# A change to a kernel

A Trainium2 kernel in Tile for eight cores. Each change is traced through the code before it is run; then its result is given, and at the end why.

## The inputs

From the reference program:

~~~python
D_MODEL = 1024
BATCH = 1
SEQ = 512
DEPTH = 2
N_A_LAYERS = DEPTH // 2
N_B_LAYERS = DEPTH - N_A_LAYERS
GDN_HEADS = 8
GDN_DK = 128
GDN_DV = 128
GDN_QK_WIDTH = GDN_HEADS * GDN_DK
GDN_V_WIDTH = GDN_HEADS * GDN_DV
GDN_CONV = 4
GDN_CHUNK = 64
GDN_IN_WIDTH = 2 * GDN_QK_WIDTH + 2 * GDN_V_WIDTH + 2 * GDN_HEADS
FOX_HEADS = 16
FOX_HD = 64
FOX_WIDTH = FOX_HEADS * FOX_HD
FOX_QBLOCK = 128
KV_WIDTH = 2 * FOX_WIDTH + FOX_HEADS
D_FF = int(math.ceil(8 * D_MODEL / 3 / 256) * 256)
RMS_EPS = 1e-6
kernel_name = "yoco_gdn_fox_hybrid"
_drawn_inputs = setup_float32
def setup_float32(seed: int = 0) -> dict:
    key = jax.random.key(0)
    ks = jax.random.split(key, 20)
    f32 = jnp.float32
    def w(k, shape, fan_in):
        return jax.random.normal(k, shape, f32) * (fan_in ** -0.5)
    def gain(k, shape):
        return 1.0 + 0.1 * jax.random.normal(k, shape, f32)
    x = jax.random.normal(ks[0], (BATCH, SEQ, D_MODEL), f32)
    a_init = jax.random.uniform(ks[9], (N_A_LAYERS, GDN_HEADS), f32, 1.0, 16.0)
    dt = jnp.exp(jax.random.uniform(ks[10], (N_A_LAYERS, GDN_HEADS), f32, math.log(1e-3), math.log(0.1)))
    return {
        "x": x,
        "pre_mix_norm": gain(ks[1], (DEPTH, D_MODEL)),
        "post_mix_norm": gain(ks[2], (DEPTH, D_MODEL)),
        "pre_ffn_norm": gain(ks[3], (DEPTH, D_MODEL)),
        "post_ffn_norm": gain(ks[4], (DEPTH, D_MODEL)),
        "w_ffn_in": w(ks[5], (DEPTH, D_MODEL, 2 * D_FF), D_MODEL),
        "w_ffn_out": w(ks[6], (DEPTH, D_FF, D_MODEL), D_FF),
        "gdn_w_in": w(ks[7], (N_A_LAYERS, D_MODEL, GDN_IN_WIDTH), D_MODEL),
        "gdn_conv": w(ks[8], (N_A_LAYERS, GDN_CONV, 2 * GDN_QK_WIDTH + GDN_V_WIDTH), GDN_CONV),
        "gdn_a_log": jnp.log(a_init),
        "gdn_dt_bias": dt + jnp.log(-jnp.expm1(-dt)),
        "gdn_out_norm": gain(ks[11], (N_A_LAYERS, GDN_DV)),
        "gdn_w_out": w(ks[12], (N_A_LAYERS, GDN_V_WIDTH, D_MODEL), GDN_V_WIDTH),
        "kv_norm": gain(ks[13], (D_MODEL,)),
        "w_kv": w(ks[14], (D_MODEL, KV_WIDTH), D_MODEL),
        "b_forget": 2.0 + 0.5 * jax.random.normal(ks[15], (FOX_HEADS,), f32),
        "fox_w_q": w(ks[16], (N_B_LAYERS, D_MODEL, FOX_WIDTH), D_MODEL),
        "fox_w_o": w(ks[17], (N_B_LAYERS, FOX_WIDTH, D_MODEL), FOX_WIDTH),
    }
def setup_float32(seed=0):
    import zlib
    import numpy as np
    out = dict(_drawn_inputs(seed))
    spreads = {}
    factors = {}
    for name, (base, spread) in spreads.items():
        noise = np.random.default_rng([zlib.crc32(name.encode()), seed]).standard_normal(out[name].shape)
        drawn = base * np.exp(spread * noise) if base else spread * noise
        out[name] = __import__('jax').numpy.asarray(drawn.astype(out[name].dtype))
    for name, factor in factors.items():
        out[name] = (out[name] * factor).astype(out[name].dtype)
    return out
def setup_inputs():
    return {k: jnp.asarray(v).astype(jnp.bfloat16) for k, v in setup_float32(0).items()}
~~~

## The kernel

This version passes the check below. Parts that the changes do not touch are left out, as marked.

~~~python
import math
import ml_dtypes
import numpy as np
import concourse.bass as bass
from concourse import mybir
CORES = [list(range(8))]
ALU = mybir.AluOpType
DepClass = mybir.DependencyClass
ACTF = mybir.ActivationFunctionType
AX = mybir.AxisListType.X
BF = mybir.dt.bfloat16
F32 = mybir.dt.float32
EPS = 1e-6
NEG = -1e30
LEVELS = [1, 2, 4, 8, 16, 32, 64]
FT = [(0, 128), (128, 128), (256, 96)]
def input_shard_spec():
    eight = ("core_a", "core_b", "hbm")
    return {
        "w_ffn_out": (None, eight, None),
        "gdn_a_log": (None, eight),
        "gdn_dt_bias": (None, eight),
        "b_forget": (eight,),
    }
# ... lines 25 to 34 left out
def kernel(tc, ins, outs):
    nc = tc.nc
    out = outs[0]
    PE, V, S, G, Q = nc.tensor, nc.vector, nc.scalar, nc.gpsimd, nc.sync
# ... lines 39 to 41 left out
    NB = cb_np.shape[1]
    with tc.sbuf_pool(name="sb", bufs=1) as pool, tc.sbuf_pool(name="wk", bufs=2) as work, tc.sbuf_pool(name="one", bufs=1) as one, tc.psum_pool(name="pa", bufs=4) as pa, tc.psum_pool(name="pb", bufs=4) as pb:
        def sb(name, shape, dt=BF):
            return pool.tile(shape, dt, name=name)
        def wk(tag, shape, dt=BF):
            return work.tile(shape, dt, name=tag, tag=tag)
        turn = [0]
        def bank(which=None, bf=False):
            if which is None:
                which = turn[0]
                turn[0] ^= 1
            shape, dt = ([128, 1024], BF) if bf else ([128, 512], F32)
            return (pb.tile(shape, dt, name="psb", tag="psb") if which else pa.tile(shape, dt, name="psa", tag="psa"))
        def bankb(which=None):
            return bank(which, True)
        xs = wk("hg", [128, 4, 1024])
        for b in range(4):
            Q.dma_start(out=xs[:, b, :], in_=ins["x"][0][b * 128:(b + 1) * 128])
        identt = sb("identt", [128, 128])
        S.dma_start(out=identt[:], in_=id_d[:, :])
        ident = identt[:]
        rows = sb("rows", [128, 128])
        S.dma_start(out=rows[0:16], in_=ins["pre_mix_norm"][:, :].rearrange("l (k p) -> (l k) p", p=128))
        pid = Q.partition_id()
        win = ins["gdn_w_in"][0].rearrange("(k p) c -> p k c", p=128)
        wqkvz = sb("wqkvz", [128, 8, 512])
        def load_w(j):
            Q.dma_start(out=wqkvz[:, :, j * 128:(j + 1) * 128], in_=win[:, :, bass.ds(pid * 128 + j * 1024, 128)])
        wba = sb("wba", [128, 8, 2])
        load_w(1)
        for j in range(2):
            Q.dma_start(out=wba[:, :, j:j + 1], in_=win[:, :, bass.ds(pid + 4096 + 8 * j, 1)])
        gsc = sb("gsc", [128, 2])
        Q.dma_start(out=gsc[:, 0:1], in_=ins["gdn_a_log"][:, :].partition_broadcast(128).rearrange("q a b -> q (a b)"))
        Q.dma_start(out=gsc[:, 1:2], in_=ins["gdn_dt_bias"][:, :].partition_broadcast(128).rearrange("q a b -> q (a b)"))
        rowc = sb("rowc", [16, 128])
        for j in (1, 0, 2):
            Q.dma_start(out=rowc[4 * j:4 * j + 4, :], in_=ins["gdn_conv"][0][:, bass.ds(pid * 128 + j * 1024, 128)])
        Q.dma_start(out=rowc[12:13], in_=ins["gdn_out_norm"][:, :])
        cb = sb("cb", [128, NB])
        Q.dma_start(out=cb[:], in_=cb_d[:, :])
        maskA = cb[:, 0:128]
        maskB = cb[:, 128:256]
        lmask = [cb[:, 256 + 64 * i:320 + 64 * i] for i in range(7)]
        o1 = 256 + 64 * 7
        m1t = cb[:, o1:o1 + 64]
        trib = cb[:, o1 + 64:o1 + 192]
        for j in (0, 2, 3):
            load_w(j)
        for i, nm in enumerate(["post_mix_norm", "pre_ffn_norm", "post_ffn_norm"]):
            Q.dma_start(out=rows[16 * i + 16:16 * i + 32], in_=ins[nm][:, :].rearrange("l (k p) -> (l k) p", p=128))
        Q.dma_start(out=rows[64:72], in_=ins["kv_norm"][:].rearrange("(k p) -> k p", p=128))
        bfg = sb("bfg", [128, 2])
        Q.dma_start(out=bfg[:], in_=ins["b_forget"][:].partition_broadcast(128))
        xq = sb("xq", [64, 1024])
        Q.dma_start(out=xq[:], in_=ins["x"][0][bass.ds(pid * 64, 64)])
        wout = one.tile([128, 8, 1024], BF, name="wout", tag="wo")
        Q.dma_start(out=wout[:], in_=ins["gdn_w_out"][0].rearrange("(k p) c -> p k c", p=128))
# ... lines 100 to 120 left out
        def order(after, before, cls=DepClass.NoSync):
            tc.add_manual_dep(after.ins, before.ins.name, mybir.DependencyInfo(cls, mybir.DependencyReason.DATA), reason="order")
        acts, tables = [], []
        def act(*a, **kw):
            i = S.activation(*a, **kw)
            if tables:
                order(i, tables[-1])
            acts.append(i)
            return i
        def table(name):
            t = S.preload_act_table_set(name)
            for i in acts:
                order(t, i)
            if tables:
                order(t, tables[-1])
            acts.clear()
            tables.append(t)
        LNEXP, SILU = "natural_log_exp_and_others", "silu_and_others"
# ... lines 139 to 142 left out
        eps = epst[:, 0:1]
        onesb_t = sb("onesb", [128, 128])
        V.memset(onesb_t[:], 1.0)
        onesb = onesb_t[:]
# ... lines 147 to 149 left out
        cpad = sb("cpad", [128, 3, 515])
        V.memset(cpad[:, :, 0:3], 0.0)
        normf = sb("normf", [128, 72], F32)
        def nbc(i):
            return normf[:, i * 8:i * 8 + 8].unsqueeze(2).to_broadcast([128, 8, 64])
        PRE_MIX, POST_MIX, PRE_FFN, POST_FFN, KVN = 0, 2, 4, 6, 8
        def v3(t):
            return t[:].rearrange("p (k t) -> p k t", k=8)
        def ch(i):
            return slice(i * 128, (i + 1) * 128)
        def all_gather(dst, src, pattern="R p k t -> S p k (R t)"):
            with tc.collective(replica_groups=CORES, shared_outs=[dst], sems=1) as cc:
                (s,) = cc.sems
                inc = cc.remote_dma_broadcast_einops(dst, src, remote_sem=s, repeat=pattern)
                cc.wait_inc(s, inc, acquire=[dst])
        def all_to_all(dst, src):
            with tc.collective(replica_groups=CORES, shared_outs=[dst], sems=1) as cc:
                (s,) = cc.sems
                inc = cc.remote_dma_broadcast_einops(dst, src, remote_sem=s, rearrange="R p S f -> S p R f")
                cc.wait_inc(s, inc, acquire=[dst])
        def tok3(ap):
            return ap.rearrange("p (r t) -> p r t", r=8)
        def half(t, s, which):
            return t.rearrange("p (n two s) -> p n two s", two=2, s=s)[:, :, which, :]
        def ns(ap, s):
            return ap.rearrange("p (n s) -> p n s", s=s)
        def bc128(c):
            return c.to_broadcast([128, 128])
        def colb(c):
            return c.unsqueeze(2).to_broadcast([128, 4, 128])
        zz = sb("zz", [128, 512])
# ... lines 181 to 185 left out
        def warm(n):
            for _ in range(n):
                w_ = bank(1)
                PE.matmul(w_[:], zz[:, 0:128], zz[:], start=True, stop=True)
        manual = tc.manual_schedule(engines={mybir.EngineType.PE, mybir.EngineType.Activation, mybir.EngineType.DVE})
        manual.__enter__()
        junk = [one.tile([128, 512], BF, name="junk%d" % i, tag="fs%d" % (3 + i)) for i in range(2)]
        hA = wk("hg", [128, 8, 512])
        ssx = sb("ssx", [128, 4, 4], F32)
        identft = sb("identf", [128, 128], F32)
        identf = identft[:]
        V.tensor_copy(identf, ident)
        T = [sb("T%d" % i, [128, 256]) for i in range(2)]
        X = [sb("X%d" % i, [128, 256]) for i in range(2)]
        def stats(b):
            act(junk[0][:], xs[:, b, 0:512], ACTF.Square, accum_out=ssx[:, 0, b:b + 1])
            V.tensor_tensor_reduce(junk[1][:], xs[:, b, 512:1024], xs[:, b, 512:1024], 1.0, 0.0, ALU.mult, ALU.add, ssx[:, 1, b:b + 1])
        def xpose(hf, tps):
            for b in (2 * hf, 2 * hf + 1):
                for k in range(8):
                    c0 = (k % 4) * 256 + (b % 2) * 128
                    PE.transpose(tps[k // 4][:, c0:c0 + 128], xs[:, b, ch(k)], ident)
        def evac(hf, tps):
            for k in (0, 5, 1, 6, 2, 7, 3, 4):
                src = tps[k // 4][:, (k % 4) * 256:(k % 4) * 256 + 256]
                dst = hA[:, k, hf * 256:hf * 256 + 256]
                if k < 5:
                    V.tensor_scalar(dst, src, normf[:, k:k + 1], None, ALU.mult)
                else:
                    act(dst, src, ACTF.Copy, scale=normf[:, k:k + 1])
        warm(5)
        nps = bankb(1)
        PE.transpose(nps[:, 0:16], rows[0:16, :], ident[0:16, 0:16])
        stats(0)
        V.tensor_copy(normf[:, 0:16], nps[:, 0:16])
        tps0 = [bankb(0) for _ in range(2)]
        xpose(0, tps0)
        stats(1)
        evac(0, tps0)
        tps1 = [bankb(0) for _ in range(2)]
        xpose(1, tps1)
        evac(1, tps1)
        stats(2)
        stats(3)
        rr = ssx[:, 2, :]
        V.tensor_tensor(rr, ssx[:, 0, :], ssx[:, 1, :], ALU.add)
        act(rr, rr, ACTF.Ln, bias=eps, scale=1.0 / 1024)
        act(rr, rr, ACTF.Exp, scale=-0.5)
        def proj(j, which):
            p_ = bank(which)
            def mms(ks):
                for k in ks:
                    PE.matmul(p_[:], wqkvz[:, k, ch(j)], hA[:, k, :], start=(k == 0), stop=(k == 7))
            return p_, mms
        kproj, kmm = proj(1, 0)
        kmm(range(8))
        cps_ = bankb(1)
        PE.transpose(cps_[:, 0:13], rowc[0:13, :], ident[0:13, 0:13])
        ctf = sb("ctf", [128, 13], F32)
        V.tensor_copy(ctf[:], cps_[:, 0:13])
        onf = ctf[:, 12:13]
        cdiag = sb("cdiag", [128, 12, 128])
        for j in (4, 5, 6, 7):
            V.tensor_scalar(cdiag[:, j, :], ident, ctf[:, j:j + 1], None, ALU.mult)
        for j in (0, 1, 2, 3, 8, 9, 10, 11):
            G.tensor_scalar(cdiag[:, j, :], ident, ctf[:, j:j + 1], None, ALU.mult)
        ba = bank(1)
        for j in range(4):
            for k in range(8):
                PE.matmul(ba[:, 2 * j:2 * j + 2], hA[:, k, ch(j)], wba[:, k, :], start=(k == 0), stop=(k == 7))
        qproj, qmm = proj(0, 1)
        qmm(range(4))
        rsp = bank(0)
        for i in range(4):
            PE.matmul(rsp[:, ch(i)], bc128(rr[:, i:i + 1]), identf, start=True, stop=True)
        rsb = sb("rsb", [128, 512], F32)
        act(rsb[:], rsp[:], ACTF.Copy)
        qmm(range(4, 8))
        gsf = sb("gsf", [128, 4], F32)
        V.tensor_copy(gsf[:, 0:2], gsc[:])
        act(gsf[:, 2:3], gsf[:, 0:1], ACTF.Exp)
        nega, dtb = gsf[:, 2:3], gsf[:, 1:2]
        bav = ba[:, 0:8].rearrange("p (j c) -> p c j", c=2)
        sm = sb("sm", [128, 18, 4], F32)
        vv = sm[:, 0:2, :]
        sp2 = sm[:, 2:4, :]
        spb, spa = sm[:, 2, :], sm[:, 3, :]
        g, lnb, beta, nG, eG, ekd, egl, be, Gc, Gb = [sm[:, i, :] for i in range(6, 16)]
        V.tensor_tensor(vv, bav, rr.unsqueeze(1).to_broadcast([128, 2, 4]), ALU.mult)
        V.tensor_scalar(vv[:, 0, :], vv[:, 0, :], -1.0, None, ALU.mult)
        V.tensor_scalar(vv[:, 1, :], vv[:, 1, :], dtb, None, ALU.add)
        act(sp2, vv, ACTF.Abs)
        act(sp2, sp2, ACTF.Exp, scale=-1.0)
        act(sp2, sp2, ACTF.Ln, bias=1.0)
        V.tensor_tensor(cpad[:, 1, 3:515], kproj[:], rsb[:], ALU.mult)
        trif = sb("trif", [128, 128], F32)
        V.tensor_copy(trif[:], trib)
        tri = trif[:]
        V.scalar_tensor_tensor(sp2, vv, 0.0, sp2, ALU.max, ALU.add)
        V.tensor_scalar(g, spa, nega, -1.0, ALU.mult, ALU.mult)
        V.tensor_scalar(lnb, spb, -1.0, None, ALU.mult)
        def conv(j, which):
            p_ = bank(which)
            for i in range(4):
                PE.matmul(p_[:], cdiag[:, 4 * j + i, :], cpad[:, j, i:i + 512], start=(i == 0), stop=(i == 3))
            return p_
        sg_ = {}
        def sig1(src, n):
            sg_[n] = (wk("sg_e", [128, 512], F32), wk("sg_s", [128, 512]))
            act(sg_[n][0][:], src, ACTF.Exp, scale=-1.0)
        def sig2(n):
            act(sg_[n][0][:], sg_[n][0][:], ACTF.Ln, bias=1.0)
        def sig3(n):
            act(sg_[n][1][:], sg_[n][0][:], ACTF.Exp, scale=-1.0)
            return sg_[n][1]
        convk = conv(1, 0)
        gps = bank(1)
        PE.matmul(gps[:, 0:4], tri, g, start=True, stop=True)
        PE.matmul(gps[:, 4:8], onesf, g, start=True, stop=True)
        V.tensor_tensor(Gb, gps[:, 0:4], lnb, ALU.add)
        V.tensor_scalar(nG, gps[:, 0:4], -1.0, None, ALU.mult)
        V.tensor_copy(Gc, gps[:, 0:4])
        V.tensor_tensor(ekd, gps[:, 4:8], nG, ALU.add)
        sig1(convk[:], "k")
        sig2("k")
        growb = bank(0)
        for i in range(4):
            PE.matmul(growb[:, ch(i)], bc128(Gb[:, i:i + 1]), identf, start=True, stop=False)
            PE.matmul(growb[:, ch(i)], ident, maskB, start=False, stop=True)
        sgk = sig3("k")
        ck = sb("cv1", [128, 512])
        V.tensor_tensor(ck[:], convk[:], sgk[:], ALU.mult)
        sqk = wk("sq", [128, 512])
        V.tensor_tensor(sqk[:], ck[:], ck[:], ALU.mult)
        g3 = bank(1)
        for i in range(4):
            PE.matmul(g3[:, ch(i)], bc128(Gc[:, i:i + 1]), identf, start=True, stop=False)
            PE.matmul(g3[:, ch(i)], ident, maskB, start=False, stop=True)
        decTb = sb("decTb", [128, 512])
        for i in range(4):
            act(decTb[:, ch(i)], growb[:, ch(i)], ACTF.Exp, bias=nG[:, i:i + 1])
        vproj, vmm = proj(2, 1)
        vmm(range(0, 4))
        V.tensor_tensor(cpad[:, 0, 3:515], qproj[:], rsb[:], ALU.mult)
        for i in range(2):
            for t in (T, X):
                V.tensor_copy(t[i][:].rearrange("p (i c) -> p i c", i=2), ident.unsqueeze(1).to_broadcast([128, 2, 128]))
        kn = bank(0)
        PE.matmul(kn[:], onesb, sqk[:], start=True, stop=True)
        vmm(range(4, 8))
        lnr = wk("lnr", [128, 512], F32)
        act(lnr[:], kn[:], ACTF.Ln, bias=eps)
        rnk = wk("rn", [128, 512])
        act(rnk[:], lnr[:], ACTF.Exp, scale=-0.5)
        kT = sb("kT", [128, 512])
        V.tensor_tensor(kT[:], ck[:], rnk[:], ALU.mult)
        convq = conv(0, 1)
        kkp = bank(0)
        for i in range(4):
            PE.matmul(kkp[:, ch(i)], kT[:, ch(i)], kT[:, ch(i)], start=True, stop=True)
        U = sb("U", [128, 512])
        for g2 in range(2):
            gs = slice(256 * g2, 256 * g2 + 256)
            V.tensor_tensor(U[:, gs], kkp[:, gs], decTb[:, gs], ALU.mult)
        V.tensor_tensor(cpad[:, 2, 3:515], vproj[:], rsb[:], ALU.mult)
        wps = {}
        def stepA_pe(li, j):
            s = LEVELS[li]
            wp = wps[j] = bank(0)
            for i in range(2):
                r_ = half(ident if s == 1 else T[j][:, ch(i)], s, 0)
                PE.matmul(ns(wp[:, i * 64:(i + 1) * 64], s), U[:, ch(2 * j + i)], r_, start=True, stop=True)
        def stepA_dve(li, j):
            s = LEVELS[li]
            wp = wps[j]
            if s == 1:
                w1 = wk("w1", [128, 128])
                V.tensor_tensor(w1[:].rearrange("p (i c) -> p i c", i=2), wp[:, 0:128].rearrange("p (i c) -> p i c", i=2),
                                lmask[0].unsqueeze(1).to_broadcast([128, 2, 64]), ALU.mult)
                V.tensor_tensor(half(T[j][:], 1, 0), half(T[j][:], 1, 0), w1[:].unsqueeze(2), ALU.add)
                return
            V.tensor_tensor(half(Ws[j][li - 1][:], s, 0).rearrange("p (i n) s -> p i n s", i=2), wp[:, 0:128].rearrange("p (i n s) -> p i n s", i=2, s=s),
                            ns(lmask[li], s).unsqueeze(1).to_broadcast([128, 2, 64 // s, s]), ALU.mult)
        def stepX1(j):
            x1 = wk("x1", [128, 128])
            V.tensor_tensor(x1[:].rearrange("p (i c) -> p i c", i=2), half(U[:, 256 * j:256 * j + 256], 1, 1).rearrange("p (i n) o -> p i (n o)", i=2),
                            m1t.unsqueeze(1).to_broadcast([128, 2, 64]), ALU.mult)
            V.tensor_tensor(half(X[j][:], 1, 1), half(X[j][:], 1, 1), x1[:].unsqueeze(2), ALU.add)
# ... lines 374 to 387 left out
        kd = sb("kd", [128, 4, 128])
        decT = sb("decT", [128, 512])
        eGr = sb("eGr", [128, 512])
        zs = sb("zs", [128, 512])
        gz = sb("gz", [128, 512])
        cq = sb("cv0", [128, 512])
        vT = sb("cv2", [128, 512])
        qT = sb("qT", [128, 512])
        qd = sb("qd", [128, 512])
        aqk = sb("aqk", [128, 512])
        h = {}
        def f_smalls():
            act(eG, gps[:, 0:4], ACTF.Exp)
            act(egl, gps[:, 4:8], ACTF.Exp)
            act(beta, lnb, ACTF.Exp)
            act(ekd, ekd, ACTF.Exp)
            act(be, Gb, ACTF.Exp)
        def f_grow2():
            grow2 = bank(1)
            for i in range(4):
                PE.matmul(grow2[:, ch(i)], bc128(Gc[:, i:i + 1]), identf, start=True, stop=True)
            act(eGr[:], grow2[:], ACTF.Exp)
            G.tensor_tensor(qd[:], qT[:], eGr[:], ALU.mult)
        def f_dec():
            for i in range(4):
                act(decT[:, ch(i)], g3[:, ch(i)], ACTF.Exp, bias=nG[:, i:i + 1])
        def f_qmul():
            V.tensor_tensor(cq[:], convq[:], sg_["q"][1][:], ALU.mult)
            h["sqq"] = wk("sq", [128, 512])
            G.tensor_tensor(h["sqq"][:], cq[:], cq[:], ALU.mult)
        def f_qn():
            h["qn"] = bank(1)
            PE.matmul(h["qn"][:], onesb, h["sqq"][:], start=True, stop=True)
        def f_qln():
            h["lnq"] = wk("lnr", [128, 512], F32)
            act(h["lnq"][:], h["qn"][:], ACTF.Ln, bias=eps)
        def f_qex():
            h["rnq"] = wk("rn", [128, 512])
            act(h["rnq"][:], h["lnq"][:], ACTF.Exp, scale=-0.5, bias=epst[:, 1:2])
        def f_qT():
            V.tensor_tensor(qT[:], cq[:], h["rnq"][:], ALU.mult)
        def f_qk():
            h["qk"] = bank(1)
            for i in range(4):
                PE.matmul(h["qk"][:, ch(i)], kT[:, ch(i)], qT[:, ch(i)], start=True, stop=True)
        def f_aqk():
            V.tensor_tensor(aqk[:], h["qk"][:], decT[:], ALU.mult)
        def f_ktp():
            h["ktp"] = bankb(1)
            for i in range(4):
                PE.transpose(h["ktp"][:, ch(i)], kT[:, ch(i)], ident)
        def k3():
            return h["ktp"][:, 0:512].rearrange("p (i d) -> p i d", i=4)
        def f_rhsk():
            for i in range(4):
                act(rhs[:, i, 0:128], h["ktp"][:, ch(i)], ACTF.Copy, scale=be[:, i:i + 1])
        def f_kd():
            for i in range(4):
                act(kd[:, i, :], h["ktp"][:, ch(i)], ACTF.Copy, scale=ekd[:, i:i + 1])
        def f_cv(a, b):
            def f():
                if a == 0:
                    h["cv"] = bank(1)
                for i in range(a, b):
                    PE.matmul(h["cv"][:], cdiag[:, 8 + i, :], cpad[:, 2, i:i + 512], start=(i == 0), stop=(i == 3))
            return f
        def f_vmul():
            V.tensor_tensor(vT[:], h["cv"][:], sg_["v"][1][:], ALU.mult)
        def f_vtp():
            h["vtp"] = bankb(1)
            for i in range(4):
                PE.transpose(h["vtp"][:, ch(i)], vT[:, ch(i)], ident)
        def f_rhsv():
            V.tensor_tensor(rhs[:, :, 128:256], h["vtp"][:, 0:512].rearrange("p (i d) -> p i d", i=4), colb(beta), ALU.mult)
        def f_z(a, b):
            def f():
                if a == 0:
                    h["z"] = proj(3, 1)
                h["z"][1](range(a, b))
            return f
        def f_zs():
            V.tensor_tensor(zs[:], h["z"][0][:], rsb[:], ALU.mult)
        def f_gz():
            G.tensor_tensor(gz[:], zs[:], sg_["z"][1][:], ALU.mult)
        mid = {
            (0, 0): [lambda: sig1(convq[:], "q"), lambda: sig2("q")],
            (0, 1): [lambda: sig3("q"), f_qmul],
            (1, 0): [f_smalls],
            (1, 1): [lambda: sig1(h["cv"][:], "v")],
            (2, 0): [lambda: sig2("v")],
            (2, 1): [f_qln],
            (3, 0): [f_qex],
            (3, 1): [f_qT],
            (4, 0): [lambda: sig3("v"), f_vmul],
            (4, 1): [f_zs],
            (5, 0): [f_aqk],
            (5, 1): [f_rhsv],
        }
        pe_at = {
            (0, 1): [f_cv(0, 2)],
            (1, 0): [f_cv(2, 4)],
            (1, 1): [f_ktp],
            (2, 0): [f_qn, f_z(0, 1)],
            (2, 1): [f_z(1, 3)],
            (3, 0): [f_z(3, 5)],
            (3, 1): [f_z(5, 6)],
            (4, 0): [f_qk, f_z(6, 7)],
            (4, 1): [f_z(7, 8), f_vtp],
            (5, 0): [f_grow2],
        }
        late = {
            (1, 1): [f_dec],
            (2, 1): [f_rhsk],
            (3, 1): [f_kd],
            (5, 0): [lambda: sig1(zs[:], "z")],
            (5, 1): [lambda: sig2("z")],
            (6, 0): [lambda: sig3("z"), f_gz],
        }
        mid[(4, 1)] = []
        mid[(5, 0)] = [f_zs, f_aqk]
        def run(tab, key):
            for f in tab.get(key, []):
                f()
        stepA_pe(0, 0)
        stepA_pe(0, 1)
        stepA_dve(0, 0)
        run(mid, (0, 0))
        stepX1(0)
        run(pe_at, (0, 0))
        stepA_pe(1, 0)
        stepA_dve(0, 1)
        run(mid, (0, 1))
        stepX1(1)
        run(pe_at, (0, 1))
        for li in range(1, 7):
            for j in range(2):
                stepA_dve(li, j)
                if j == 0:
                    stepA_pe(li, 1)
                elif li < 6:
                    stepA_pe(li + 1, 0)
                run(mid, (li, j))
                stepB(li, j)
                run(pe_at, (li, j))
                run(late, (li, j))
        wu = sb("wu", [128, 4, 256])
        MT = sb("MT", [128, 2, 128])
# ... lines 535 to 553 left out
        def mt(j):
            c = 1 + j
            mp = bank(0)
            PE.matmul(mp[:, 0:128], wu[:, c, 0:128], kd[:, c, :], start=True, stop=True)
            V.scalar_tensor_tensor(MT[:, j, :], ident, egl[:, c:c + 1], mp[:, 0:128], ALU.mult, ALU.subtract)
        def qeff(lo, hi):
            qp = bank(0)
            for i in range(lo, hi):
                PE.matmul(qp[:, ch(i)], wu[:, i, 0:128], aqk[:, ch(i)], start=True, stop=True)
            V.tensor_tensor(qe[:, 128 * lo:128 * hi], qd[:, 128 * lo:128 * hi], qp[:, 128 * lo:128 * hi], ALU.subtract)
# ... lines 564 to 607 left out
        manual.__exit__(None, None, None)
        def warm_on(src, n):
            for _ in range(n):
                w_ = bank()
                PE.matmul(w_[:], zz[:, 0:128], src, start=True, stop=True)
        SEGS = [(0, 6), (6, 2)]
        def out_proj(o_, w_, name):
# ... lines 615 to 624 left out
            return segs
        def sumsq(segs, extra=None):
            ss = bank()
            for t, c0, n in segs:
# ... lines 629 to 634 left out
            return ss
        def scaled(dst, segs, w):
            for t, c0, n in segs:
                V.tensor_tensor(dst[:, c0 * 64:(c0 + n) * 64].rearrange("p (k t) -> p k t", k=n), t[:, 0:n * 64].rearrange("p (k t) -> p k t", k=n),
                                w[:, c0:c0 + n].unsqueeze(2).to_broadcast([128, n, 64]), ALU.mult)
        def rs_of(ss, out_, dt):
            ln = wk("ln64", [128, 65], F32)[:, 0:64]
            act(ln[:], ss[:, 0:64], ACTF.Ln, bias=eps, scale=1.0 / 1024)
            act(out_, ln[:], ACTF.Exp, scale=-0.5)
        def b64(t, n=8):
            return t.unsqueeze(1).to_broadcast([128, n, 64])
        def wbc(t):
            return t.unsqueeze(2).to_broadcast([128, 8, 64])
        def nw(i):
            return normf[:, i * 8:i * 8 + 8]
        class Next:
            pass
        def chain(xin, xw0, segs, wpost, wboth, name, early=False):
# ... lines 653 to 663 left out
            R = 65 if early else 64
            rgt = one.tile([128, 520], F32, name="rg", tag="rg")
# ... lines 666 to 678 left out
            def send_r(r_):
                incs.append(cc.remote_dma_broadcast_einops(n.rg, r_, remote_sem=cc.sems[len(parts)], repeat="R p t -> S p R t"))
# ... lines 681 to 697 left out
            for hf, (k0, k1) in enumerate(parts):
                cc.wait_inc(cc.sems[hf], incs[hf], acquire=[n.hT[:, k0:k1, :]])
            fwp = one.tile([128, 512], F32, name="fw", tag="fw")
            scaled(fwp, segs, wpost)
# ... lines 702 to 716 left out
        def ffn(l, nx, extra=None, gap=None):
            hT, rb = nx.hT, nx.rb
            ac = one.tile([128, 3, 512], BF, name="act", tag="act")
            ps = [[bank(0), bank(1)] for _ in FT]
            def mms(m, gu, ks):
                f0, fn = FT[m]
                off = 352 * gu
                for k in ks:
                    i = PE.matmul(ps[m][gu][0:fn, :], wgu[l][:, k, off + f0:off + f0 + fn], hT[:, k, :], start=(k == 0), stop=(k == 7))
                return i
# ... lines 727 to 735 left out
            def omm(c, ms):
                if c not in outs_:
                    outs_[c] = bank()
                for m in ms:
                    fn = FT[m][1]
                    PE.matmul(outs_[c][:], w2[l][0:fn, m, c * 128:(c + 1) * 128], ac[0:fn, m, :], start=(m == 0), stop=(m == 2))
# ... lines 742 to 759 left out
            PIECES = [(0, 2), (2, 2), (4, 2), (6, 1), (7, 1)]
            fs = [one.tile([128, 8, 64 * n], BF, name="fs%d" % pc, tag="fs%d" % pc) for pc, (_, n) in enumerate(PIECES)]
            fr = [one.tile([128, 8, 64 * n], BF, name="fr%d" % pc, tag="fr%d" % pc) for pc, (_, n) in enumerate(PIECES)]
# ... lines 763 to 803 left out
        wo = one.tile([128, 8, 1024], BF, name="wo", tag="wo")
        order(Q.dma_start(out=wo[:], in_=ins["fox_w_o"][0].rearrange("(k p) c -> p k c", p=128)), first, DepClass.Sync)
# ... lines 806 to 812 left out
        kp, qp2 = bank(0), bank(1)
        def kq(p_, w_, ks):
            for k in ks:
                PE.matmul(p_[:], w_[:, k, :], hB[:, k, :], start=(k == 0), stop=(k == 7))
# ... lines 817 to 848 left out
        def vmm_(js):
            for j in js:
                for k in range(8):
                    PE.matmul(vps[j // 2][:, ch(j % 2)], hB[:, k, ch(j)], wv_[:, k, :], start=(k == 0), stop=(k == 7))
# ... lines 853 to 877 left out
        sps, tps, pts, pvs, ons, otps = {}, {}, {}, {}, {}, {}
        def at_scores(u):
            h, i = seq[u]
            n = 128 * (i + 1)
            sp = sps[u] = bank(0)
            PE.matmul(sp[:, 0:n], qa[h][:, ch(i)], ka[h][:, 0:n], start=True, stop=False)
            PE.matmul(sp[:, ch(i)], ident, maskA, start=False, stop=True)
        def at_max(u):
            n = 128 * (seq[u][1] + 1)
            V.tensor_reduce(mx[:, u:u + 1], sps[u][:, 0:n], AX, ALU.min)
        def at_exp(u):
            n = 128 * (seq[u][1] + 1)
            pn = wk("pn", [128, 512])
            act(pn[:, 0:n], sps[u][:, 0:n], ACTF.Exp, scale=-1.0, bias=mx[:, u:u + 1])
            pts[u] = pn
        def at_tp(u):
            i = seq[u][1]
            tps[u] = bankb(1)
            for j in range(i + 1):
                PE.transpose(tps[u][:, ch(j)], pts[u][:, ch(j)], ident)
# ... lines 898 to 905 left out
        def at_pv(u):
            h, i = seq[u]
            if h == 0:
                pvs[i] = bank(1)[:, 0:130].rearrange("p (h c) -> p h c", h=2)
            for j in range(i + 1):
                PE.matmul(pvs[i][:, h, :], pts[u][:, ch(j)], va[:, j, h, :], start=(j == 0), stop=(j == i))
        def at_norm(i):
            ons[i] = wk("on", [128, 128])
            rec = sums[:, 2 * i:2 * i + 2]
            V.reciprocal(rec, pvs[i][:, :, 64])
            V.tensor_tensor(ons[i][:].rearrange("p (h c) -> p h c", h=2), pvs[i][:, :, 0:64], rec.unsqueeze(2).to_broadcast([128, 2, 64]), ALU.mult)
        def at_back(i):
            otps[i] = bankb(1)
            PE.transpose(otps[i][:, 0:128], ons[i][:], ident)
        def at_of(i):
            act(of[:, ch(i)], otps[i][:, 0:128], ACTF.Copy)
        def va_(js):
            for j in js:
                act(va[:, j, :, 0:64], vps[j // 2][:, ch(j % 2)].rearrange("p (h c) -> p h c", h=2), ACTF.Copy, scale=rc[:, j:j + 1])
# ... lines 925 to 958 left out
        x3T = sb("x3T", [128, 512])
        def backT(dst, src, ks):
            for k in ks:
                a, kk = k // 4, k % 4
                PE.transpose(dst[64 * a:64 * a + 64, ch(kk)], src[:, k * 64:(k + 1) * 64], ident)
        def keep_x3():
            xb = wk("fwb", [128, 512])
            V.tensor_copy(xb[:], n3.x[:])
            xt = bankb(1)
            backT(xt, xb, range(8))
            act(x3T[:], xt[:, 0:512], ACTF.Copy)
        fB, _ = ffn(1, n3, None, keep_x3)
# ... lines 971 to 975 left out
        for t, c0, n in fB:
# ... lines 977 to 1000 left out
~~~

## The check

Each version is built for the chip and then run in the instruction-level simulator with its race detector on. The run must end, and the outputs must be finite and agree with the reference within bounds. A version can fail by a data race, a semaphore race, a deadlock, NaN or inf, wrong values, a read of memory that it has not written, or a refusal by the build. The simulator fills memory that was never written with NaN and refuses most reads of bytes that still belong to an earlier tile. Tile gives a tile its slot at its first write; tiles of one tag take their slots in the order in which the code first writes them, while other ready work may be reordered; a deadlock over slots is found when the kernel is built.

## Change 1, to the kernel above

~~~diff
--- before.py
+++ after.py
@@ -69,15 +69,15 @@
             Q.dma_start(out=wqkvz[:, :, j * 128:(j + 1) * 128], in_=win[:, :, bass.ds(pid * 128 + j * 1024, 128)])
         wba = sb("wba", [128, 8, 2])
         load_w(1)
+        rowc = sb("rowc", [16, 128])
+        for j in (1, 0, 2):
+            Q.dma_start(out=rowc[4 * j:4 * j + 4, :], in_=ins["gdn_conv"][0][:, bass.ds(pid * 128 + j * 1024, 128)])
+        Q.dma_start(out=rowc[12:13], in_=ins["gdn_out_norm"][:, :])
         for j in range(2):
             Q.dma_start(out=wba[:, :, j:j + 1], in_=win[:, :, bass.ds(pid + 4096 + 8 * j, 1)])
         gsc = sb("gsc", [128, 2])
         Q.dma_start(out=gsc[:, 0:1], in_=ins["gdn_a_log"][:, :].partition_broadcast(128).rearrange("q a b -> q (a b)"))
         Q.dma_start(out=gsc[:, 1:2], in_=ins["gdn_dt_bias"][:, :].partition_broadcast(128).rearrange("q a b -> q (a b)"))
-        rowc = sb("rowc", [16, 128])
-        for j in (1, 0, 2):
-            Q.dma_start(out=rowc[4 * j:4 * j + 4, :], in_=ins["gdn_conv"][0][:, bass.ds(pid * 128 + j * 1024, 128)])
-        Q.dma_start(out=rowc[12:13], in_=ins["gdn_out_norm"][:, :])
         cb = sb("cb", [128, NB])
         Q.dma_start(out=cb[:], in_=cb_d[:, :])
         maskA = cb[:, 0:128]
@@ -214,53 +214,75 @@
                 else:
                     act(dst, src, ACTF.Copy, scale=normf[:, k:k + 1])
         warm(5)
+        tps0 = [bankb(0) for _ in range(2)]
+        tps1 = [bankb(0) for _ in range(2)]
+        def xpose_b(b, tps):
+            for k in range(8):
+                c0 = (k % 4) * 256 + (b % 2) * 128
+                PE.transpose(tps[k // 4][:, c0:c0 + 128], xs[:, b, ch(k)], ident)
+        rr = ssx[:, 2, :]
+        def rscale(hf):
+            h_ = slice(2 * hf, 2 * hf + 2)
+            V.tensor_tensor(rr[:, h_], ssx[:, 0, h_], ssx[:, 1, h_], ALU.add)
+        def rexp(hf):
+            h_ = slice(2 * hf, 2 * hf + 2)
+            act(rr[:, h_], rr[:, h_], ACTF.Ln, bias=eps, scale=1.0 / 1024)
+            act(rr[:, h_], rr[:, h_], ACTF.Exp, scale=-0.5)
+        def rrow(hf):
+            p_ = bank(1)
+            for i in range(2):
+                PE.matmul(p_[:, ch(i)], bc128(rr[:, 2 * hf + i:2 * hf + i + 1]), identf, start=True, stop=True)
+            return p_
+        rsb = sb("rsb", [128, 512], F32)
+        hs = [slice(0, 256), slice(256, 512)]
+        xpose_b(0, tps0)
+        stats(0)
         nps = bankb(1)
         PE.transpose(nps[:, 0:16], rows[0:16, :], ident[0:16, 0:16])
-        stats(0)
         V.tensor_copy(normf[:, 0:16], nps[:, 0:16])
-        tps0 = [bankb(0) for _ in range(2)]
-        xpose(0, tps0)
+        xpose_b(1, tps0)
         stats(1)
+        rscale(0)
+        rexp(0)
         evac(0, tps0)
-        tps1 = [bankb(0) for _ in range(2)]
-        xpose(1, tps1)
+        xpose_b(2, tps1)
+        xpose_b(3, tps1)
+        stats(2)
+        rs0 = rrow(0)
+        act(rsb[:, hs[0]], rs0[:, 0:256], ACTF.Copy)
         evac(1, tps1)
-        stats(2)
-        stats(3)
-        rr = ssx[:, 2, :]
-        V.tensor_tensor(rr, ssx[:, 0, :], ssx[:, 1, :], ALU.add)
-        act(rr, rr, ACTF.Ln, bias=eps, scale=1.0 / 1024)
-        act(rr, rr, ACTF.Exp, scale=-0.5)
-        def proj(j, which):
-            p_ = bank(which)
-            def mms(ks):
-                for k in ks:
-                    PE.matmul(p_[:], wqkvz[:, k, ch(j)], hA[:, k, :], start=(k == 0), stop=(k == 7))
-            return p_, mms
-        kproj, kmm = proj(1, 0)
-        kmm(range(8))
+        kps = [bank(0), bank(0)]
+        def kproj(hf):
+            for k in range(8):
+                PE.matmul(kps[hf][:, 0:256], wqkvz[:, k, ch(1)], hA[:, k, hs[hf]], start=(k == 0), stop=(k == 7))
+        kproj(0)
         cps_ = bankb(1)
         PE.transpose(cps_[:, 0:13], rowc[0:13, :], ident[0:13, 0:13])
         ctf = sb("ctf", [128, 13], F32)
         V.tensor_copy(ctf[:], cps_[:, 0:13])
+        stats(3)
+        rscale(1)
         onf = ctf[:, 12:13]
         cdiag = sb("cdiag", [128, 12, 128])
-        for j in (4, 5, 6, 7):
+        for j in (4, 5):
+            act(cdiag[:, j, :], ident, ACTF.Copy, scale=ctf[:, j:j + 1])
+        rexp(1)
+        for j in (6, 7):
             V.tensor_scalar(cdiag[:, j, :], ident, ctf[:, j:j + 1], None, ALU.mult)
-        for j in (0, 1, 2, 3, 8, 9, 10, 11):
+        for j in (0, 1, 2, 3):
             G.tensor_scalar(cdiag[:, j, :], ident, ctf[:, j:j + 1], None, ALU.mult)
+        trif = sb("trif", [128, 128], F32)
+        G.tensor_copy(trif[:], trib)
+        tri = trif[:]
+        for j in (8, 9, 10, 11):
+            G.tensor_scalar(cdiag[:, j, :], ident, ctf[:, j:j + 1], None, ALU.mult)
+        kproj(1)
+        V.tensor_tensor(cpad[:, 1, 3:259], kps[0][:, 0:256], rsb[:, hs[0]], ALU.mult)
+        rs1 = rrow(1)
         ba = bank(1)
         for j in range(4):
             for k in range(8):
                 PE.matmul(ba[:, 2 * j:2 * j + 2], hA[:, k, ch(j)], wba[:, k, :], start=(k == 0), stop=(k == 7))
-        qproj, qmm = proj(0, 1)
-        qmm(range(4))
-        rsp = bank(0)
-        for i in range(4):
-            PE.matmul(rsp[:, ch(i)], bc128(rr[:, i:i + 1]), identf, start=True, stop=True)
-        rsb = sb("rsb", [128, 512], F32)
-        act(rsb[:], rsp[:], ACTF.Copy)
-        qmm(range(4, 8))
         gsf = sb("gsf", [128, 4], F32)
         V.tensor_copy(gsf[:, 0:2], gsc[:])
         act(gsf[:, 2:3], gsf[:, 0:1], ACTF.Exp)
@@ -271,83 +293,112 @@
         sp2 = sm[:, 2:4, :]
         spb, spa = sm[:, 2, :], sm[:, 3, :]
         g, lnb, beta, nG, eG, ekd, egl, be, Gc, Gb = [sm[:, i, :] for i in range(6, 16)]
-        V.tensor_tensor(vv, bav, rr.unsqueeze(1).to_broadcast([128, 2, 4]), ALU.mult)
-        V.tensor_scalar(vv[:, 0, :], vv[:, 0, :], -1.0, None, ALU.mult)
-        V.tensor_scalar(vv[:, 1, :], vv[:, 1, :], dtb, None, ALU.add)
-        act(sp2, vv, ACTF.Abs)
-        act(sp2, sp2, ACTF.Exp, scale=-1.0)
-        act(sp2, sp2, ACTF.Ln, bias=1.0)
-        V.tensor_tensor(cpad[:, 1, 3:515], kproj[:], rsb[:], ALU.mult)
-        trif = sb("trif", [128, 128], F32)
-        V.tensor_copy(trif[:], trib)
-        tri = trif[:]
-        V.scalar_tensor_tensor(sp2, vv, 0.0, sp2, ALU.max, ALU.add)
-        V.tensor_scalar(g, spa, nega, -1.0, ALU.mult, ALU.mult)
-        V.tensor_scalar(lnb, spb, -1.0, None, ALU.mult)
+        sg_ = {}
         def conv(j, which):
             p_ = bank(which)
             for i in range(4):
                 PE.matmul(p_[:], cdiag[:, 4 * j + i, :], cpad[:, j, i:i + 512], start=(i == 0), stop=(i == 3))
             return p_
-        sg_ = {}
-        def sig1(src, n):
-            sg_[n] = (wk("sg_e", [128, 512], F32), wk("sg_s", [128, 512]))
-            act(sg_[n][0][:], src, ACTF.Exp, scale=-1.0)
+        def convh(hf):
+            p_ = bank(0)
+            for i in range(4):
+                PE.matmul(p_[:, 0:256], cdiag[:, 4 + i, :], cpad[:, 1, i + 256 * hf:i + 256 * hf + 256], start=(i == 0), stop=(i == 3))
+            return p_
+        def sig1(src, n, w=512):
+            sg_[n] = (wk("sg_e", [128, 512], F32)[:, 0:w], wk("sg_s", [128, 512])[:, 0:w])
+            act(sg_[n][0], src, ACTF.Exp, scale=-1.0)
         def sig2(n):
-            act(sg_[n][0][:], sg_[n][0][:], ACTF.Ln, bias=1.0)
+            act(sg_[n][0], sg_[n][0], ACTF.Ln, bias=1.0)
         def sig3(n):
-            act(sg_[n][1][:], sg_[n][0][:], ACTF.Exp, scale=-1.0)
+            act(sg_[n][1], sg_[n][0], ACTF.Exp, scale=-1.0)
             return sg_[n][1]
-        convk = conv(1, 0)
+        ck = sb("cv1", [128, 512])
+        kT = sb("kT", [128, 512])
+        sqk = wk("sq", [128, 512])
+        rnk = wk("rn", [128, 512])
+        lnr = wk("lnr", [128, 512], F32)
+        U = sb("U", [128, 512])
+        decTb = sb("decTb", [128, 512])
+        def kmul(hf, cv):
+            V.tensor_tensor(ck[:, hs[hf]], cv[:, 0:256], sg_["k%d" % hf][1], ALU.mult)
+            V.tensor_tensor(sqk[:, hs[hf]], ck[:, hs[hf]], ck[:, hs[hf]], ALU.mult)
+        def knorm_pe(hf):
+            p_ = bank(0)
+            PE.matmul(p_[:, 0:256], onesb, sqk[:, hs[hf]], start=True, stop=True)
+            return p_
+        def knorm(hf, p_):
+            act(lnr[:, hs[hf]], p_[:, 0:256], ACTF.Ln, bias=eps)
+            act(rnk[:, hs[hf]], lnr[:, hs[hf]], ACTF.Exp, scale=-0.5)
+        def kfin(hf):
+            V.tensor_tensor(kT[:, hs[hf]], ck[:, hs[hf]], rnk[:, hs[hf]], ALU.mult)
+        def kk_pe(hf):
+            p_ = bank(0)
+            for i in range(2):
+                c_ = ch(2 * hf + i)
+                PE.matmul(p_[:, ch(i)], kT[:, c_], kT[:, c_], start=True, stop=True)
+            return p_
+        def u_of(hf, p_):
+            V.tensor_tensor(U[:, hs[hf]], p_[:, 0:256], decTb[:, hs[hf]], ALU.mult)
+        def grow_pe(src, hf, which):
+            p_ = bank(which)
+            for i in range(2):
+                PE.matmul(p_[:, ch(i)], bc128(src[:, 2 * hf + i:2 * hf + i + 1]), identf, start=True, stop=False)
+                PE.matmul(p_[:, ch(i)], ident, maskB, start=False, stop=True)
+            return p_
+        def dec_of(dst, p_, hf):
+            for i in range(2):
+                act(dst[:, ch(2 * hf + i)], p_[:, ch(i)], ACTF.Exp, bias=nG[:, 2 * hf + i:2 * hf + i + 1])
+        def proj(j, which):
+            p_ = bank(which)
+            def mms(ks):
+                for k in ks:
+                    PE.matmul(p_[:], wqkvz[:, k, ch(j)], hA[:, k, :], start=(k == 0), stop=(k == 7))
+            return p_, mms
+        cv0 = convh(0)
+        sig1(cv0[:, 0:256], "k0", 256)
+        act(rsb[:, hs[1]], rs1[:, 0:256], ACTF.Copy)
+        V.tensor_tensor(vv, bav, rr.unsqueeze(1).to_broadcast([128, 2, 4]), ALU.mult)
+        V.tensor_scalar(vv[:, 0, :], vv[:, 0, :], -1.0, None, ALU.mult)
+        V.tensor_scalar(vv[:, 1, :], vv[:, 1, :], dtb, None, ALU.add)
+        V.tensor_tensor(cpad[:, 1, 259:515], kps[1][:, 0:256], rsb[:, hs[1]], ALU.mult)
+        act(sp2, vv, ACTF.Abs)
+        sig2("k0")
+        act(sp2, sp2, ACTF.Exp, scale=-1.0)
+        sig3("k0")
+        act(sp2, sp2, ACTF.Ln, bias=1.0)
+        cv1 = convh(1)
+        kmul(0, cv0)
+        V.scalar_tensor_tensor(sp2, vv, 0.0, sp2, ALU.max, ALU.add)
+        V.tensor_scalar(g, spa, nega, -1.0, ALU.mult, ALU.mult)
+        V.tensor_scalar(lnb, spb, -1.0, None, ALU.mult)
+        sig1(cv1[:, 0:256], "k1", 256)
+        sig2("k1")
+        kn0 = knorm_pe(0)
         gps = bank(1)
         PE.matmul(gps[:, 0:4], tri, g, start=True, stop=True)
         PE.matmul(gps[:, 4:8], onesf, g, start=True, stop=True)
+        knorm(0, kn0)
+        sig3("k1")
         V.tensor_tensor(Gb, gps[:, 0:4], lnb, ALU.add)
         V.tensor_scalar(nG, gps[:, 0:4], -1.0, None, ALU.mult)
         V.tensor_copy(Gc, gps[:, 0:4])
         V.tensor_tensor(ekd, gps[:, 4:8], nG, ALU.add)
-        sig1(convk[:], "k")
-        sig2("k")
-        growb = bank(0)
-        for i in range(4):
-            PE.matmul(growb[:, ch(i)], bc128(Gb[:, i:i + 1]), identf, start=True, stop=False)
-            PE.matmul(growb[:, ch(i)], ident, maskB, start=False, stop=True)
-        sgk = sig3("k")
-        ck = sb("cv1", [128, 512])
-        V.tensor_tensor(ck[:], convk[:], sgk[:], ALU.mult)
-        sqk = wk("sq", [128, 512])
-        V.tensor_tensor(sqk[:], ck[:], ck[:], ALU.mult)
-        g3 = bank(1)
-        for i in range(4):
-            PE.matmul(g3[:, ch(i)], bc128(Gc[:, i:i + 1]), identf, start=True, stop=False)
-            PE.matmul(g3[:, ch(i)], ident, maskB, start=False, stop=True)
-        decTb = sb("decTb", [128, 512])
-        for i in range(4):
-            act(decTb[:, ch(i)], growb[:, ch(i)], ACTF.Exp, bias=nG[:, i:i + 1])
-        vproj, vmm = proj(2, 1)
-        vmm(range(0, 4))
+        gb0 = grow_pe(Gb, 0, 1)
+        kfin(0)
+        kmul(1, cv1)
+        dec_of(decTb, gb0, 0)
+        kk0 = kk_pe(0)
+        kn1 = knorm_pe(1)
+        gb1 = grow_pe(Gb, 1, 1)
+        knorm(1, kn1)
+        u_of(0, kk0)
+        dec_of(decTb, gb1, 1)
+        kfin(1)
+        kk1 = kk_pe(1)
+        qproj, qmm = proj(0, 1)
+        qmm(range(8))
+        u_of(1, kk1)
         V.tensor_tensor(cpad[:, 0, 3:515], qproj[:], rsb[:], ALU.mult)
-        for i in range(2):
-            for t in (T, X):
-                V.tensor_copy(t[i][:].rearrange("p (i c) -> p i c", i=2), ident.unsqueeze(1).to_broadcast([128, 2, 128]))
-        kn = bank(0)
-        PE.matmul(kn[:], onesb, sqk[:], start=True, stop=True)
-        vmm(range(4, 8))
-        lnr = wk("lnr", [128, 512], F32)
-        act(lnr[:], kn[:], ACTF.Ln, bias=eps)
-        rnk = wk("rn", [128, 512])
-        act(rnk[:], lnr[:], ACTF.Exp, scale=-0.5)
-        kT = sb("kT", [128, 512])
-        V.tensor_tensor(kT[:], ck[:], rnk[:], ALU.mult)
-        convq = conv(0, 1)
-        kkp = bank(0)
-        for i in range(4):
-            PE.matmul(kkp[:, ch(i)], kT[:, ch(i)], kT[:, ch(i)], start=True, stop=True)
-        U = sb("U", [128, 512])
-        for g2 in range(2):
-            gs = slice(256 * g2, 256 * g2 + 256)
-            V.tensor_tensor(U[:, gs], kkp[:, gs], decTb[:, gs], ALU.mult)
-        V.tensor_tensor(cpad[:, 2, 3:515], vproj[:], rsb[:], ALU.mult)
         wps = {}
         def stepA_pe(li, j):
             s = LEVELS[li]
@@ -402,19 +453,35 @@
             act(beta, lnb, ACTF.Exp)
             act(ekd, ekd, ACTF.Exp)
             act(be, Gb, ACTF.Exp)
+        def f_g3():
+            h["g3"] = [grow_pe(Gc, hf, 1) for hf in range(2)]
+        def f_cq(a, b):
+            def f():
+                if a == 0:
+                    h["cq"] = bank(1)
+                for i in range(a, b):
+                    PE.matmul(h["cq"][:], cdiag[:, i, :], cpad[:, 0, i:i + 512], start=(i == 0), stop=(i == 3))
+            return f
+        def f_vp(a, b):
+            def f():
+                if a == 0:
+                    h["v"] = proj(2, 1)
+                h["v"][1](range(a, b))
+            return f
+        def f_cpv():
+            V.tensor_tensor(cpad[:, 2, 3:515], h["v"][0][:], rsb[:], ALU.mult)
         def f_grow2():
             grow2 = bank(1)
             for i in range(4):
                 PE.matmul(grow2[:, ch(i)], bc128(Gc[:, i:i + 1]), identf, start=True, stop=True)
             act(eGr[:], grow2[:], ACTF.Exp)
             G.tensor_tensor(qd[:], qT[:], eGr[:], ALU.mult)
-        def f_dec():
-            for i in range(4):
-                act(decT[:, ch(i)], g3[:, ch(i)], ACTF.Exp, bias=nG[:, i:i + 1])
+        def f_dec(hf):
+            return lambda: dec_of(decT, h["g3"][hf], hf)
         def f_qmul():
-            V.tensor_tensor(cq[:], convq[:], sg_["q"][1][:], ALU.mult)
+            V.tensor_tensor(cq[:], h["cq"][:], sg_["q"][1], ALU.mult)
             h["sqq"] = wk("sq", [128, 512])
-            G.tensor_tensor(h["sqq"][:], cq[:], cq[:], ALU.mult)
+            V.tensor_tensor(h["sqq"][:], cq[:], cq[:], ALU.mult)
         def f_qn():
             h["qn"] = bank(1)
             PE.matmul(h["qn"][:], onesb, h["sqq"][:], start=True, stop=True)
@@ -438,12 +505,12 @@
                 PE.transpose(h["ktp"][:, ch(i)], kT[:, ch(i)], ident)
         def k3():
             return h["ktp"][:, 0:512].rearrange("p (i d) -> p i d", i=4)
-        def f_rhsk():
-            for i in range(4):
-                act(rhs[:, i, 0:128], h["ktp"][:, ch(i)], ACTF.Copy, scale=be[:, i:i + 1])
-        def f_kd():
-            for i in range(4):
-                act(kd[:, i, :], h["ktp"][:, ch(i)], ACTF.Copy, scale=ekd[:, i:i + 1])
+        k3t = sb("k3t", [128, 512])
+        def f_k3():
+            act(k3t[:], h["ktp"][:, 0:512], ACTF.Copy)
+            kv = k3t[:].rearrange("p (i d) -> p i d", i=4)
+            G.tensor_tensor(kd[:], kv, colb(ekd), ALU.mult)
+            G.tensor_tensor(rhs[:, :, 0:128], kv, colb(be), ALU.mult)
         def f_cv(a, b):
             def f():
                 if a == 0:
@@ -452,7 +519,7 @@
                     PE.matmul(h["cv"][:], cdiag[:, 8 + i, :], cpad[:, 2, i:i + 512], start=(i == 0), stop=(i == 3))
             return f
         def f_vmul():
-            V.tensor_tensor(vT[:], h["cv"][:], sg_["v"][1][:], ALU.mult)
+            V.tensor_tensor(vT[:], h["cv"][:], sg_["v"][1], ALU.mult)
         def f_vtp():
             h["vtp"] = bankb(1)
             for i in range(4):
@@ -468,43 +535,44 @@
         def f_zs():
             V.tensor_tensor(zs[:], h["z"][0][:], rsb[:], ALU.mult)
         def f_gz():
-            G.tensor_tensor(gz[:], zs[:], sg_["z"][1][:], ALU.mult)
+            G.tensor_tensor(gz[:], zs[:], sg_["z"][1], ALU.mult)
         mid = {
-            (0, 0): [lambda: sig1(convq[:], "q"), lambda: sig2("q")],
-            (0, 1): [lambda: sig3("q"), f_qmul],
-            (1, 0): [f_smalls],
-            (1, 1): [lambda: sig1(h["cv"][:], "v")],
-            (2, 0): [lambda: sig2("v")],
-            (2, 1): [f_qln],
-            (3, 0): [f_qex],
-            (3, 1): [f_qT],
-            (4, 0): [lambda: sig3("v"), f_vmul],
-            (4, 1): [f_zs],
-            (5, 0): [f_aqk],
-            (5, 1): [f_rhsv],
+            (0, 0): [f_smalls, f_dec(0)],
+            (0, 1): [f_dec(1)],
+            (2, 0): [f_cpv],
+            (3, 0): [f_qmul],
+            (4, 1): [f_qT, f_vmul],
+            (5, 0): [f_zs],
+            (5, 1): [f_aqk],
+            (6, 0): [f_rhsv],
         }
         pe_at = {
-            (0, 1): [f_cv(0, 2)],
-            (1, 0): [f_cv(2, 4)],
-            (1, 1): [f_ktp],
-            (2, 0): [f_qn, f_z(0, 1)],
-            (2, 1): [f_z(1, 3)],
-            (3, 0): [f_z(3, 5)],
-            (3, 1): [f_z(5, 6)],
-            (4, 0): [f_qk, f_z(6, 7)],
-            (4, 1): [f_z(7, 8), f_vtp],
-            (5, 0): [f_grow2],
+            (0, 0): [f_ktp, f_cq(0, 2)],
+            (0, 1): [f_cq(2, 4), f_grow2],
+            (1, 0): [f_vp(4, 6)],
+            (1, 1): [f_vp(6, 8)],
+            (2, 0): [f_cv(0, 2)],
+            (2, 1): [f_cv(2, 4), f_z(0, 1)],
+            (3, 0): [f_qn, f_z(1, 3)],
+            (3, 1): [f_z(3, 5)],
+            (4, 0): [f_z(5, 7)],
+            (4, 1): [f_z(7, 8), f_qk, f_vtp],
         }
         late = {
-            (1, 1): [f_dec],
-            (2, 1): [f_rhsk],
-            (3, 1): [f_kd],
+            (0, 1): [f_k3],
+            (1, 0): [lambda: sig1(h["cq"][:], "q")],
+            (1, 1): [lambda: sig2("q")],
+            (2, 0): [lambda: sig3("q")],
+            (2, 1): [lambda: sig1(h["cv"][:], "v")],
+            (3, 0): [lambda: sig2("v"), f_qln],
+            (3, 1): [f_qex],
+            (4, 0): [lambda: sig3("v")],
             (5, 0): [lambda: sig1(zs[:], "z")],
             (5, 1): [lambda: sig2("z")],
             (6, 0): [lambda: sig3("z"), f_gz],
         }
-        mid[(4, 1)] = []
-        mid[(5, 0)] = [f_zs, f_aqk]
+        f_g3()
+        f_vp(0, 4)()
         def run(tab, key):
             for f in tab.get(key, []):
                 f()
@@ -519,6 +587,7 @@
         run(mid, (0, 1))
         stepX1(1)
         run(pe_at, (0, 1))
+        run(late, (0, 1))
         for li in range(1, 7):
             for j in range(2):
                 stepA_dve(li, j)
~~~

### Trace

1. Hunks in order.
 - Hunk 1: the `rowc` loads move ahead of `wba` and `gsc` on queue Q.
 - Hunk 2: the front is split into halves `hs`. It touches `tps0`, `tps1`, `ssx`/`rr`, `rsb`, `kps`, `cps_`, `cdiag`, `trif` (now on G) and `rs0`/`rs1`, in tags psa and psb.
 - Hunk 3: the k path is halved (`convh`, `kmul`, `knorm`, `kk_pe`, `u_of`, `grow_pe`, `dec_of`), with tags sg_e, sg_s, sq, rn and lnr. `proj` moves. The block with `for t in (T, X): V.tensor_copy(...)` goes out.
 - Hunk 4: `f_g3`, `f_cq`, `f_vp` and `f_cpv` are new; `f_dec` takes `hf`; `f_qmul` squares on V.
 - Hunk 5: `f_k3` with the new tile `k3t` replaces `f_rhsk` and `f_kd`.
 - Hunks 6 and 7: the `sg_` entries are already sliced; the tables `mid`, `pe_at` and `late` are rewritten; `f_g3()` and `f_vp(0, 4)()` are called before the loop.
 - Hunk 8: `run(late, (0, 1))` is added.

2. Hunk 1: does any reader of `rowc` precede it? The first is `PE.transpose(cps_[:, 0:13], rowc[0:13, :], ...)`, far below. Rows 0 to 11 come from three loads and row 12 from `gdn_out_norm`. The order among independent loads changes no value.

3. Half statistics: does `rscale(0)` read columns 0 and 1 after both writers? `stats(0)` and `stats(1)` write `ssx[:, 0, b]` and `ssx[:, 1, b]` before it in the code. `rscale(1)` follows `stats(2)` and `stats(3)`. `rrow(0)` follows `rexp(0)`, and `rrow(1)` follows `rexp(1)`. `vv` reads all of `rr` after both. Covered.

4. Convolution halves: `convh(0)` reads `cpad[:, 1, i:i+256]`; for i=3 that is 3..258, and `cpad[:, 1, 3:259]` is written before it. `convh(1)` reads 256..514 at most; 259..514 is written by the multiply from `kps[1]`, which precedes `cv1 = convh(1)`. The zero pad 0..2 remains. The indices match.

5. psa slots, four banks: can the order lock up? First writes run tps0, tps0, tps1, tps1, kps0, kps1, cv0, cv1, kn0, kk0, kn1, kk1. kps0 waits for `evac(0)`, and cv0 for `evac(1)`. kn0 waits for the `cpad` multiply of kps0, and kk0 for that of kps1. kn1 waits for `sig1` and `kmul(0)`, and kk1 for `sig1` and `kmul(1)`. Each releaser stands earlier in the code. No cycle appears here; `stepB` is left out, so its banks are not counted.

6. psb slots: after five warm tiles and nps the order is rs0, cps_, rs1, ba, gps, gb0, gb1, qproj, g3[0], g3[1], v. Four back from g3[0] is gps, and gps still has readers: `act(eG, gps[:, 0:4], ACTF.Exp)` in `f_smalls`, which runs at `mid[(0, 0)]`, after `f_g3()`. Does ACT need a PE instruction behind g3[0] before it reaches `f_smalls`? The ACT instruction in front is `dec_of(decTb, gb1, 1)`, whose bank is already filled. `f_smalls` reads gps, `lnb`, `ekd` and `Gb`, all produced earlier. PE proceeds.

7. The rest of psb: ktp takes qproj's bank after the `cpad[:, 0]` multiply. cq takes g3[0]'s bank after `f_dec(0)`, and grow2 takes g3[1]'s after `f_dec(1)`. cv at (2, 0) follows `f_cpv` at `mid[(2, 0)]`. z at (2, 1) follows `f_k3`, qn at (3, 0) follows `f_qmul`, qk follows the `eGr` activation, and vtp at (4, 1) follows `f_vmul`. Every release is ahead of its wait.

8. The removed T/X block: is there another writer of these tiles before their first read? The creation lines `T = [sb("T%d" % i, [128, 256]) ...]` and the same for X only name tiles. The deleted lines copied `ident` into both. No added line in any hunk writes `T[i]` or `X[i]`, and lines left unprinted are unchanged ones that the earlier version ran together with this copy.

9. First trip with those tiles: `stepA_pe(0, 0)` and `stepA_pe(0, 1)` use `ident` because s == 1. Then `stepA_dve(0, 0)` runs
`V.tensor_tensor(half(T[j][:], 1, 0), half(T[j][:], 1, 0), w1[:].unsqueeze(2), ALU.add)`
with j = 0. It reads the even columns of T[0], which nothing printed has written. `stepX1(0)` likewise reads the odd columns of X[0]. The identity that these additions build on is gone.

10. Could an unseen line fill T and X? At a middle trip, li = 1, `stepA_pe` reads `half(T[j][:, ch(i)], 2, 0)`, columns 0, 1, 4, 5 and so on. The odd ones among them were never touched even by the level-0 add, which writes even columns only. `stepB` is left out and may write T later, but the level-0 read comes before the first `stepB(1, 0)`. T is declared after the set-up lines, and the stretch left out after `stepX1` stood beside the deleted copy in the passing version. A second fill there would have made the deleted block redundant; nothing printed suggests it.

11. Moved `f_grow2`: it ends in `G.tensor_tensor(qd[:], qT[:], eGr[:], ALU.mult)`. It stood at `pe_at[(5, 0)]`, after `f_qT` at `mid[(3, 1)]`. It now stands at `pe_at[(0, 1)]`, while `f_qT` stands at `mid[(4, 1)]`. `qT` is made by `sb("qT", ...)` and its only printed writer is `V.tensor_tensor(qT[:], cq[:], h["rnq"][:], ALU.mult)`. So `qd` is computed from `qT` before `qT` has been written. Dependencies follow program order, so the later write becomes a write after a read and does not feed `qd`. `qeff` then reads `qd`. This is a second, independent read of unwritten bytes.

12. Remaining new operands. `f_k3` puts `k3t` (SBUF), `ekd` and `be` (SBUF) on G. The Trainium skill's PSUM page bars GpSimd from PSUM; here ACT first copies ktp out to `k3t`, so the rule is kept. `trif` on G reads `trib` in SBUF. `cdiag` 4 and 5 are written by ACT from SBUF.

13. Tag reuse: sg_e and sg_s have two buffers and serve k0, k1, q, v and z. q takes k0's pair after `kmul(0)`; v takes k1's after `kmul(1)`; z takes q's after `f_qmul` at (3, 0). `sig1(zs[:], "z")` at `late[(5, 0)]` follows `f_zs` at `mid[(5, 0)]`. This part is sound, and `k3t` adds only 1024 bytes per partition.

14. Weighing: the T[0] read in `stepA_dve(0, 0)` is met first in program order, with X[0] next and `qT` in `f_grow2` shortly after. None depends on timing. T, X and `qT` sit in a one-buffer pool under distinct names, so their bytes hold no value written under those names. NaN would follow downstream, but the read of unwritten memory comes first, whether it is reported by the build or by the simulator. The forecast is a failure by reading memory that was never written.

Verdict before the run: it reads memory that it has not written, or goes out of bounds (chance of passing: 2 in 100).

### Result

The version read memory that it had not written, or went out of bounds.

~~~text
concourse.bass_interp.WorkerFailure: Worker process crashed during simulation: 1 (exit code 1), 2 (exit code 1), 3 (exit code 1), 4 (exit code 1), 5 (exit code 1), 6 (exit code 1), 7 (exit code 1), 8 (exit code 1)
Worker 1 raised RuntimeError: Attempt to read data for sbuf tensor T0_213 (id: 48) accessed memory that's uninitialized
(The other workers' errors are in this exception's `raised`, and on stderr.)
~~~

## Trying a fix

Steps 8 and 9 found it: all eight workers stop on `T0_213`, the tile `T[0]`, whose identity copy went out with the T/X block. `X[0]` has the same fault. The patch restores the block and cures step 11's early read of `qT` by `f_grow2`.

~~~diff
--- before.py
+++ after.py
@@ -400,4 +400,7 @@
         u_of(1, kk1)
         V.tensor_tensor(cpad[:, 0, 3:515], qproj[:], rsb[:], ALU.mult)
+        for i in range(2):
+            for t in (T, X):
+                V.tensor_copy(t[i][:].rearrange("p (i c) -> p i c", i=2), ident.unsqueeze(1).to_broadcast([128, 2, 128]))
         wps = {}
         def stepA_pe(li, j):
@@ -476,5 +479,4 @@
                 PE.matmul(grow2[:, ch(i)], bc128(Gc[:, i:i + 1]), identf, start=True, stop=True)
             act(eGr[:], grow2[:], ACTF.Exp)
-            G.tensor_tensor(qd[:], qT[:], eGr[:], ALU.mult)
         def f_dec(hf):
             return lambda: dec_of(decT, h["g3"][hf], hf)
@@ -494,4 +496,5 @@
         def f_qT():
             V.tensor_tensor(qT[:], cq[:], h["rnq"][:], ALU.mult)
+            G.tensor_tensor(qd[:], qT[:], eGr[:], ALU.mult)
         def f_qk():
             h["qk"] = bank(1)
~~~

The four copies now precede `stepA_dve(0, 0)` and `stepX1(0)`, and `qd` is formed after both `qT` and `eGr` are written. The patch adds no tile and no PSUM bank, and the copies wait for nothing behind them on the Vector queue. The remaining risk is a fault that the early stop hid: names or bank use in left-out lines, or rounding in the new `f_k3` path. Both look smaller than the chance of a pass. Chance of passing: 85 in 100.

The patched version passed the check.

All eight workers crashed, but the printed message names `T0_213` for worker 1 alone. The pass confirms that the patched version fills T and X before their first reads and forms `qd` after `qT`; it was not run on a chip. The patch cures both faults. Only the first was seen in a message, and the `qT` hunks were not tested alone. It gives up the change's removal of the four copies from the Vector queue, and the earlier place of the `qd` multiply. The copies could also stand where T and X are made.

## Why change 1 failed

The rule that decides comes from the check: SBUF must be written before it is read, and an in-place add reads its own destination. `sb` only names a tile. Before the change, the identity copies stood ahead of the level-0 adds in program order, and `f_grow2` stood after `f_qT`, which protected the `qd` multiply by the same rule.

By the code a chip would be harmed too: it would add `w1` to whatever bytes lay there instead of to the identity, and the later levels build on the result.

The trace in hindsight. Steps 8 and 9 decided the failure, and step 11 named a second fault that the code bears out. The slot orders of steps 5 to 7 and the column ranges of steps 4 and 10 hold.

The result settles step 10's doubt: no left-out line fills T[0] before its first read. Step 5 left `stepB`'s banks uncounted; the patched version keeps the change's bank order and passed, so they brought no deadlock.

The second fault, step 11's `qd` computed from unwritten `qT`, was not reached by the failing run.

To carry over. When a rewrite removes a block or moves a helper earlier, check for each tile the block wrote, and each operand the helper reads, that another line still writes it before the first read; an in-place update reads its own destination.
